# A change to a kernel

A Trainium2 kernel in raw Bass. Each change is traced through the code before it is run; then its result is given, and at the end why.

## The inputs

From the reference program:

~~~python
D_MODEL = 1024
BATCH = 1
SEQ = 256
DEPTH = 2
HEAD_DIM = 64
N_MIXERS = 2
MOBA_HEADS = 16
MOBA_BLOCK = 256
MOBA_TOPK = 3
MOBA_Q_CHUNK = 32
DIL_GROUPS = ((128, 1), (512, 4), (2048, 16))
DIL_HEADS_PER_GROUP = 4
DIL_HEADS = DIL_HEADS_PER_GROUP * len(DIL_GROUPS)
DIL_BLOCK = 128
D_FF = 4 * D_MODEL
ROPE_THETA = 10000.0
LN_EPS = 1e-5
DEEPNORM_ALPHA = (2.0 * DEPTH) ** 0.25
DEEPNORM_BETA = (8.0 * DEPTH) ** -0.25
N_LAYERS_A = (DEPTH + N_MIXERS - 1) // N_MIXERS
N_LAYERS_B = DEPTH // N_MIXERS
CONV_DIM = D_MODEL
CONV_KERNEL = 31
RET_QK_DIM = 256
RET_V_DIM = 512
RET_HEADS = D_MODEL // RET_QK_DIM
RET_QK_WIDTH = RET_HEADS * RET_QK_DIM
RET_V_WIDTH = RET_HEADS * RET_V_DIM
RET_CHUNK = 128
ROPE_BASE = 10000.0
N_BRANCHES = 2
IN_SIZES = (CONV_DIM, CONV_DIM, RET_QK_WIDTH, RET_QK_WIDTH, RET_V_WIDTH, RET_V_WIDTH, D_MODEL, D_MODEL)
IN_WIDTH = sum(IN_SIZES)
IN_SPLITS = tuple(int(s) for s in np.cumsum(IN_SIZES)[:-1])
D_FF_2 = 2816
N_EXPERTS = 8
def setup_inputs(seed=0):
    out = dict(first_inputs(seed))
    for name, value in second_inputs(seed + 1).items():
        if name != "x":
            out[name + "_2"] = value
    return out
def setup_inputs(seed=0):
    import zlib
    import numpy as np
    out = dict(_drawn_inputs(seed))
    spreads = {}
    factors = {'b_dw_2': 8.0, 'ln_conv_g_2': 22.118, 'ln_conv_b_2': 23.815}
    for name, (base, spread) in spreads.items():
        noise = np.random.default_rng([zlib.crc32(name.encode()), seed]).standard_normal(out[name].shape)
        drawn = base * np.exp(spread * noise) if base else spread * noise
        out[name] = __import__('jax').numpy.asarray(drawn.astype(out[name].dtype))
    for name, factor in factors.items():
        out[name] = (out[name] * factor).astype(out[name].dtype)
    return out
~~~

## The kernel

This version passes the check below. Parts that the changes do not touch are left out, as marked.

~~~python
from contextlib import ExitStack
import numpy as np
import concourse.bass as bass
from concourse import mybir
P = 128
S = 256
D = 1024
KT = D // P
TT = S // P
UNIT = 2048
RAWS = 4
HEAD = 64
HALF_HIDDEN = 2048
# ... lines 14 to 19 stand in the diff
TAPS = 31
ALPHA = float(4.0 ** 0.25)
EPS = 1e-5
# ... lines 23 to 27 left out
I32 = mybir.dt.int32
# ... lines 29 to 31 left out
AX = mybir.AxisListType
PCOL = {}
_n = 0
# ... lines 35 to 41 stand in the diff
NPAR = _n
ORDER = [("ada0", 24, "ada"), ("ada1", 24, "ada"),
         ("aqk", 8, "T"), ("av", 4, "N"), ("ao", 4, "T"),
# ... lines 45 to 56 left out
def plan():
# ... lines 58 to 61 left out
    for name, n, kind in ORDER:
        p = Phase()
        p.name, p.n, p.kind, p.g0, p.uses0 = name, n, kind, g, list(uses)
        p.moe = name in ("gu1", "dn1")
        p.g_e, p.uses_e = (33, eu) if p.moe else (0, [0] * RAWS)
        p.raw_back = None if prev_n is None else [
            min(prev_n - i for i in range(prev_n) if i % RAWS == s) if prev_n > s else RAWS for s in range(RAWS)]
# ... lines 69 to 75 stand in the diff
        ga = {"gu": n // 2, "pb": n, "pq": n, "pv": n, "pr": n, "pg": n}.get(name[:2], 0)
# ... lines 77 to 83 stand in the diff
        prev_n = n
        phases[name] = p
# ... lines 86 to 90 left out
PH, STREAM = plan()
TOTAL = PH["gu1"].g0 + 33 * EXPERTS
LOOKAHEAD = 2
def lin(const, *terms):
    for reg, k in terms:
        if k and not (isinstance(reg, int) and reg == 0):
            const = reg * k + const
    return const
def build(nc, wstream, xT, par, posb, consts, blockA, decay, outT):
    with ExitStack() as ctx:
        def sb(name, shape, dt=F32):
            return ctx.enter_context(nc.sbuf_tensor(name, shape, dt))
        def sem(name):
            return ctx.enter_context(nc.semaphore(name))
        raw = sb("raw", [P, RAWS, UNIT])
        wh = sb("wh", [P, 2, UNIT], F32R)
        wl = sb("wl", [P, 2, UNIT], F32R)
# ... lines 108 to 114 stand in the diff
        std = sb("std", [P, S])
        rstd = sb("rstd", [P, S])
# ... lines 117 to 120 left out
        st = sb("st", [P, 128])
        ix = sb("ix", [P, 16], U32)
        pos = sb("pos", [P, S], I32)
        work = sb("work", [P, 14592])
# ... lines 125 to 131 stand in the diff
        RG = view(work, 0, 4096, "p (j t) -> p j t", t=S)
        GC = view(work, 4096, 2048, "p (j t) -> p j t", t=S)
# ... lines 134 to 136 left out
        CV = view(work, 10480, 2048, "p (j t) -> p j t", t=S)
        SRC = view(work, 12528, 2048, "p (j t) -> p j t", t=S)
        ON = view(work, 8192, 4096, "p (h n d) -> p h n d", h=RET_HEADS, n=TT)
        RQ = view(ret, 0, 2048, "p (j t) -> p j t", t=S)
        RK = view(ret, 2048, 2048, "p (j t) -> p j t", t=S)
# ... lines 142 to 144 left out
        QK = view(work, 0, 4096, "p (j t) -> p j t", t=S)
        VN = view(work, 4096, 2048, "p (t c) -> p t c", t=TT)
        RC = view(work, 6144, 1024, "p (b c) -> p b c", b=2)
        SS = view(work, 7168, 3 * TRI, "p (g c) -> p g c", g=3)
        PT = view(work, 8320, 3 * TRI, "p (g c) -> p g c", g=3)
        MASK = view(work, 9472, 4 * TRI, "p (g c) -> p g c", g=4)
        COSA = work[:, 11008:11264]
        SINA = work[:, 11264:11520]
# ... lines 153 to 165 stand in the diff
        landed = [sem(f"raw_landed{s}") for s in range(RAWS)]
        hi_split = sem("hi_split")
        lo_split = sem("lo_split")
        consumed = sem("consumed")
        drained_act = sem("drained_act")
        drained_dve = sem("drained_dve")
        consts_in = sem("consts_in")
# ... lines 173 to 182 left out
        hf_ready = sem("hf_ready")
        mh_ready = sem("mh_ready")
        hidden_ready = sem("hidden_ready")
# ... lines 186 to 214 left out
        o_normed = sem("o_normed")
        g_turned = sem("g_turned")
# ... lines 217 to 226 stand in the diff
        c_act = sem("c_act")
        block = ctx.enter_context(nc.Block())
        def run_units(eng, ph, emit, ahead=LOOKAHEAD):
            nb = max((ph.n - ahead) // RAWS, 0)
            if nb > 1:
                with eng.Fori(0, nb) as b:
                    for s in range(RAWS):
                        emit(b, s)
# ... lines 235 to 240 stand in the diff
            if isinstance(b, int) and RAWS * b + s2 >= ph.n:
                i = RAWS * b + s2 - ph.n
                return ph.next, i // RAWS, i % RAWS, (e + 1 if ph.name == "dn1" else e)
            return ph, b + s2 // RAWS, s2 % RAWS, e
        def unit_no(ph, b, s, e, k=1, add=0):
            return lin(k * (ph.g0 + s) + add, (b, k * RAWS), (e, k * ph.g_e))
        @block.sync
        def _(sp):
            sp.dma_start(cs[:], consts).then_inc(consts_in, 16)
            sp.dma_start(pr[:], par).then_inc(par_in, 16)
            def stream(ph, e=0):
                def load(b, s, peeled):
                    if peeled and ph.raw_back is not None:
                        sp.wait_ge(lo_split, lin(2 * (ph.g0 - ph.raw_back[s] + 1), (e, 2 * ph.g_e)))
                    elif not peeled:
                        sp.wait_ge(lo_split, unit_no(ph, b, s, e, 2, -2 * RAWS + 2))
                    sp.dma_start(raw[:, s, :], wstream[unit_no(ph, b, s, e)]).then_inc(landed[s], 16)
                for s in range(min(RAWS, ph.n)):
                    load(0, s, True)
                nb = ph.n // RAWS
                if nb > 1:
                    with sp.Fori(1, nb) as b:
                        for s in range(RAWS):
# ... lines 264 to 280 stand in the diff
                    sp.dma_start(x[:], xT).then_inc(x_in, 16)
                    sp.dma_start(pos[:], posb).then_inc(pos_in, 16)
                    sp.dma_start(work[:, 9472:11520], blockA).then_inc(blocka_in, 16)
                if name[:2] == "pb":
                    sp.wait_ge(consumed, 2 * ph.g0)
                    sp.dma_start(ret[:, 8192:8192 + 1536], decay).then_inc(decay_in, 16)
            sp.wait_ge(final, 1)
            sp.dma_start(outT, x[:]).then_inc(out_done, 16)
            sp.wait_ge(out_done, 16)
        @block.scalar
        def _(act):
            A = nc.scalar.activation
# ... lines 293 to 303 left out
            def split_ahead(ph, b, s, e=0):
                split(*ahead_of(ph, b, s, e))
            def filled(ph, b, s, e=0):
                act.wait_ge(consumed, unit_no(ph, b, s, e, 2, 2))
            def columns(name, drain=None):
                ph = PH[name]
                if drain is not None and ph.dd0 > 4:
                    act.wait_ge(drained_dve, ph.dd0)
                def one(b, s):
                    split_ahead(ph, b, s)
                    if drain is not None:
                        filled(ph, b, s)
                        drain(lin(s, (b, RAWS)), ps[:, s, :]).then_inc(drained_act, 1)
                run_units(act, ph, one)
# ... lines 318 to 323 left out
            def layer_norm(src):
# ... lines 325 to 329 left out
                A(std[:], ps[:, 5, 0:S], ACT.Sqrt, bias=col("eps")).then_inc(ln_std, 1)
            nl = [0]
            def relu_phase(name):
                ph, n0 = PH[name], nl[0]
                nl[0] += ph.n
                def one(b, s):
                    split_ahead(ph, b, s)
                    filled(ph, b, s)
                    A(SG, ps[:, s, :], ACT.Relu).then_inc(nonlin, 1)
                    act.wait_ge(hf_ready, lin(n0 + s + 1, (b, RAWS)))
# ... lines 340 to 356 stand in the diff
            act.wait_ge(par_in, 16)
# ... lines 358 to 363 stand in the diff
            columns("ada1")
            act.wait_ge(trig_arg, 1)
            A(cosr[:], std[:], ACT.Sin)
            A(sinr[:], rstd[:], ACT.Sin).then_inc(trig_done, 1)
            def attention(groups, heads_of, g0, h0):
                G = len(heads_of(0))
                for i in range(groups):
                    act.wait_ge(mx_ready, g0 + i + 1)
# ... lines 372 to 419 left out
            for l in range(2):
# ... lines 421 to 431 left out
                for j in range(KT):
                    last = A(SRC[:, j, :], CV[:, j, :], ACT.Silu, bias=col(f"lnc_{l}b", j), scale=col(f"lnc_{l}g", j))
# ... lines 434 to 439 left out
                A(st[:, 80:88], st[:, 64:80].rearrange("p (i c) -> p i c", c=2)[:, :, 1], ACT.Sqrt,
                  bias=col("eps")).then_inc(ostd, 1)
                for i in range(8):
                    act.wait_ge(hf_ready, nl[0] + i + 1)
                    A(mh[:, 2 * i:2 * i + 2, :], RG[:, 2 * i:2 * i + 2, :], ACT.Copy).then_inc(mh_ready, 1)
# ... lines 445 to 447 left out
                xh_from(SRC)
                columns(f"wo{l}")
# ... lines 450 to 456 stand in the diff
                else:
# ... lines 458 to 469 stand in the diff
            steps = [0]
            def link(ins):
                steps[0] += 1
                ins.then_inc(pstep, 1)
                pool.wait_ge(pstep, steps[0])
            T2 = nc.gpsimd.tensor_tensor
            def rope_cos(ntiles, k0, act_total):
                pool.wait_ge(drained_act, act_total)
# ... lines 478 to 506 left out
        def _(dve):
            V = nc.vector
            steps = [0]
            def link(ins):
                steps[0] += 1
                ins.then_inc(vstep, 1)
                dve.wait_ge(vstep, steps[0])
# ... lines 514 to 521 left out
            def split_ahead(ph, b, s, e=0):
                split(*ahead_of(ph, b, s, e))
            def filled(ph, b, s, e=0):
                dve.wait_ge(consumed, unit_no(ph, b, s, e, 2, 2))
            def columns(name, drain=None, extra=None):
                ph = PH[name]
                if drain is not None and ph.da0 > 4:
                    dve.wait_ge(drained_act, ph.da0)
                def one(b, s):
                    split_ahead(ph, b, s)
                    if drain is not None:
                        filled(ph, b, s)
                        drain(b, s, ps[:, s, :]).then_inc(drained_dve, 1)
                    if extra is not None:
                        extra(lin(s, (b, RAWS)))
                run_units(dve, ph, one)
            def rows(name, drain):
                ph = PH[name]
                run_units(dve, ph, lambda b, s: split_ahead(ph, b, s))
                dve.wait_ge(consumed, 2 * (ph.g0 + ph.n))
                for m in range(KT):
                    drain(m, ps[:, m, 0:S]).then_inc(drained_dve, 1)
# ... lines 544 to 571 left out
            nl = [0, 4]
            def relu_phase(name):
                ph, n0, h0 = PH[name], nl[0], nl[1]
                nl[0] += ph.n
                nl[1] += ph.n
                def one(b, s):
                    split_ahead(ph, b, s)
                    i = lin(s, (b, RAWS))
                    dve.wait_ge(nonlin, lin(h0 + s + 1, (b, RAWS)))
                    if n0 or s or b:
                        dve.wait_ge(hidden_ready, lin(n0 + s, (b, RAWS)))
                    V.tensor_tensor(HF, SG, SG, ALU.mult).then_inc(hf_ready, 1)
                    dve.wait_ge(mh_ready, lin(n0 + s + 1, (b, RAWS)))
                    V.tensor_tensor(pair(ml, i), HF, pair(mh, i).bitcast(F32), ALU.subtract).then_inc(hidden_ready, 1)
# ... lines 586 to 605 stand in the diff
            split(PH["ada0"], 0, 1)
            for l in range(2):
                ph = PH[f"ada{l}"]
                av = ada[:, l, :].rearrange("p (i c) -> p i c", c=2)
# ... lines 610 to 615 left out
            dve.wait_ge(drained_dve, PH["aqk"].dd0)
# ... lines 617 to 621 left out
            link(V.tensor_scalar(cosr[:], cosr[:], col("invf"), None, ALU.mult))
# ... lines 623 to 708 left out
            for l in range(2):
# ... lines 710 to 721 left out
                def tap(i, wv=wv, base=base, l=l):
                    for j in range(KT):
# ... lines 724 to 726 left out
                        else:
                            dve.wait_ge(tap_done, lin(base + j + 1 - KT, (i, KT)))
                            ins = V.scalar_tensor_tensor(CV[:, j, :], U[:, j, bass.ds(i, S)],
# ... lines 730 to 785 left out
                def mix_out(b, s, bank, l=l):
                    i = lin(s, (b, RAWS))
                    for a in range(2):
                        last = gated_add(0)(2 * i + a, bank[:, a * S:a * S + S])
                    return last
                columns(f"wo{l}", mix_out)
                link(layer_norm(x[:], f"ln1_{l}g", f"ln1_{l}b"))
# ... lines 793 to 799 stand in the diff
                    link(layer_norm(x[:], "ln2_0g", "ln2_0b"))
                    modulate(1, 0).then_inc(src_ready, 1)
# ... lines 802 to 805 left out
                ixf = st[:, 16:32].rearrange("p (t c) -> p t c", t=2)
# ... lines 807 to 810 left out
                V.tensor_tensor(st[:, 32:34], mx[:, :, 1], mx[:, :, 0], ALU.subtract).then_inc(gap_ready, 1)
                dve.wait_ge(gap_exp, 1)
# ... lines 813 to 839 stand in the diff
                last.then_inc(ln_in, 1)
                layer_norm(x[:], "ln2_1g", "ln2_1b").then_inc(final, 1)
        @block.tensor
        def _(pe):
            mm = nc.tensor.matmul
            def three(out, w, m, start, stop):
                (w_h, w_l), (m_h, m_l) = w, m
                mm(out, w_l, m_h, start=start, stop=False)
                mm(out, w_h, m_l, start=False, stop=False)
# ... lines 849 to 855 stand in the diff
                    w_l = wl[:, s % 2, :].rearrange("p (m k c) -> p m k c", m=2, k=KT)
                    bank_free(b, s)
                    split_ready(ph, b, s, 0, e)
                    if kind == "N":
                        split_ready(ph, b, s, 1, e)
                        for t in range(TT):
                            for k in range(KT):
                                tok = slice(t * P, t * P + P)
                                o = ps[:, s, t * 256:t * 256 + 256].rearrange("p (a c) -> p a c", a=2)
                                mm(o, mll[:, k, tok], w_h[:, :, k, :], start=k == 0, stop=False)
                                mm(o, mhh[:, k, tok], w_l[:, :, k, :], start=False, stop=False)
# ... lines 867 to 881 stand in the diff
                def one(b, s):
                    w_h = wh[:, s % 2, :].rearrange("p (k m c) -> p k m c", k=2, m=KT)
                    w_l = wl[:, s % 2, :].rearrange("p (k m c) -> p k m c", k=2, m=KT)
                    need(b, s)
                    for kk in range(2):
                        split_ready(ph, b, s, kk, e)
                        kt = lin(2 * s + kk, (b, 2 * RAWS))
                        st0 = isinstance(b, int) and b == 0 and s == 0 and kk == 0
                        sp0 = isinstance(b, int) and RAWS * b + s == last_unit and kk == 1
                        for m in range(KT):
                            last = three(ps[:, m, 0:S], (w_h[:, kk, m, :], w_l[:, kk, m, :]),
                                         (mhh[:, kt, :], mll[:, kt, :]), st0, sp0)
                        last.then_inc(consumed, 1)
                for i in range(ph.n):
                    one(i // RAWS, i % RAWS)
# ... lines 897 to 904 left out
            def all_free(ph, e=0):
                pe.wait_ge(drained_act, lin(ph.da0, (e, ph.da_e)))
                pe.wait_ge(drained_dve, lin(ph.dd0, (e, ph.dd_e)))
# ... lines 908 to 1017 left out
            for l in range(2):
# ... lines 1019 to 1056 left out
                for i in range(8):
                    h, dd = i // 2, i % 2
                    pe.wait_ge(o_normed, 8 * l + 2 * h + 2)
                    for a in range(2):
                        for t in range(TT):
                            last = nc.tensor.transpose(
                                ps[:, i, a * S + t * P:a * S + t * P + P],
                                ON[:, h, t, (2 * dd + a) * P:(2 * dd + a) * P + P], ident)
                    last.then_inc(g_turned, 1)
                pe.wait_ge(hidden_ready, hid[0] + 8)
# ... lines 1067 to 1069 left out
                h0 = hid[0]
                hid[0] += 8
                rows(PH[f"ro{l}"], lambda b, s: None)
                moving_ready()
# ... lines 1074 to 1098 stand in the diff
                    for t in range(TT):
                        for k in range(KT):
# ... lines 1101 to 1117 stand in the diff
    return w.reshape(KT, P, n, 2, P).transpose(2, 1, 3, 0, 4).reshape(n, P, UNIT)
def row_units(w):
    n = w.shape[0] // 256
    return w.reshape(n, 2, P, D).transpose(0, 2, 1, 3).reshape(n, P, UNIT)
# ... lines 1122 to 1130 stand in the diff
            cs[64 * h + i, 2, 64 * h + 32 + i] = 1.0
    inv = (1.0 / (np.float32(10000.0) ** (np.arange(0, HEAD, 2, dtype=np.float32) / np.float32(HEAD)))).astype(np.float32)
    ang = (np.arange(S, dtype=np.float32)[:, None] * inv[None]).astype(np.float32)
    rows = np.arange(P) % 32
# ... lines 1135 to 1150 left out
    invf = (np.float32(10000.0) ** (-np.arange(P, dtype=np.float32) / np.float32(P))).astype(np.float32)
    return cs, block_a, decay, invf
def kernel(**inputs):
# ... lines 1154 to 1156 left out
    cs, block_a, decay, invf = shape_constants()
# ... lines 1158 to 1189 left out
        return np.stack([col_units(g), col_units(u)], axis=1).reshape(-1, P, UNIT)
# ... lines 1191 to 1197 left out
    def pcol(name, v):
        par[:, PCOL[name]:PCOL[name] + v.shape[1]] = v
# ... lines 1200 to 1202 left out
    for l in range(2):
# ... lines 1204 to 1206 left out
        pcol(f"bdw_{l}", feat(a["b_dw_2"][l]))
        pcol(f"bada_{l}", feat(a["b_ada_2"][l]))
# ... lines 1209 to 1215 stand in the diff
        "wstream": ws,
        "xT": np.ascontiguousarray(a["x"][0].reshape(S, KT, P).transpose(2, 1, 0)),
# ... lines 1218 to 1228 left out
~~~

## The check

Each version is built for the chip and then run in the instruction-level simulator with its race detector on. The run must end, and the outputs must be finite and agree with the reference within bounds. A version can fail by a data race, a semaphore race, a deadlock, NaN or inf, wrong values, a read of memory that it has not written, or a refusal by the build. The simulator fills memory that was never written with NaN and refuses most reads of bytes that still belong to an earlier tile.

## Change 1, to the kernel above

~~~diff
--- before.py
+++ after.py
@@ -14,6 +14,8 @@
 FF = 2816
 FT = FF // P
 EXPERTS = 8
+BLK = 128
+JOBS = 16
 RET_HEADS = 4
 RET_DK = 256
 RET_DV = 512
@@ -35,7 +37,7 @@
 for _name, _w in ([(f"lnA{i}{c}", KT) for i in range(4) for c in "gb"]
                   + [(f"ln{k}_{l}{c}", KT) for l in range(2) for k in ("c", "1", "2") for c in "gb"]
                   + [(f"bdw_{l}", KT) for l in range(2)] + [(f"bada_{l}", 48) for l in range(2)]
-                  + [("c", KT), ("invf", 1), ("iota8", 8), ("eps", 1), ("wr", 8 * EXPERTS)]
+                  + [("c", KT), ("invf", 1), ("iota", P), ("eps", 1), ("wr", 8 * EXPERTS)]
                   + [(f"wdw_{l}", KT * TAPS) for l in range(2)]):
     PCOL[_name] = _n
     _n += _w
@@ -69,7 +71,7 @@
         p.pair_back = None if prev_n is None else [
             min([prev_n - i for i in range(prev_n) if i % 2 == s]) for s in range(2)]
         if name == "gu1":
-            p.raw_back, p.pair_back = [1] * RAWS, [1, 1]
+            p.raw_back, p.pair_back = [3, 2, 1, 1], [1, 1]
         if prev_n == 3:
             p.raw_back = [3, 2, 1, 1]
         p.da0, p.dd0 = da, dd
@@ -77,7 +79,7 @@
         ga = n if name in ("aqk", "av", "bqk", "bv") else ga
         p.act_drains = ga
         p.dve_drains = {"R": 8, "relu": 0}.get(kind, n - ga)
-        p.da_e, p.dd_e = (11, 19) if p.moe else (0, 0)
+        p.da_e, p.dd_e = (11, 11) if p.moe else (0, 0)
         da, dd = da + p.act_drains, dd + p.dve_drains
         g += n
         uses = [a + b for a, b in zip(uses, slot_uses(n))]
@@ -108,7 +110,9 @@
         x = sb("x", [P, KT, S])
         xh = sb("xh", [P, KT, S], F32R)
         xl = sb("xl", [P, KT, S], F32R)
-        cs = sb("cs", [P, 3, P])
+        cs = sb("cs", [P, 4, P])
+        idr = sb("idr", [P, P], F32R)
+        ji = sb("ji", [P, JOBS + 1], I32)
         pr = sb("pr", [P, NPAR])
         cosr = sb("cosr", [P, S])
         sinr = sb("sinr", [P, S])
@@ -125,7 +129,14 @@
         with ExitStack() as hidden:
             mh = hidden.enter_context(nc.sbuf_tensor("mh", [P, FT, S], F32R))
             ml = hidden.enter_context(nc.sbuf_tensor("ml", [P, FT, S], F32R))
-        ret = sb("ret", [P, 11264])
+        with ExitStack() as mixer:
+            ret = mixer.enter_context(nc.sbuf_tensor("ret", [P, 11264], F32))
+        hnh = sb("hnh", [P, TT, D], F32R)
+        hnl = sb("hnl", [P, TT, D], F32R)
+        jmh = sb("jmh", [P, FT, BLK], F32R)
+        jml = sb("jml", [P, FT, BLK], F32R)
+        gx = sb("gx", [P, TT, BLK], F32R)
+        gt = sb("gt", [P, S], F32R)
         def view(buf, off, width, pat, **kw):
             return buf[:, off:off + width].rearrange(pat, **kw)
         ident, ones, swap = cs[:, 0, :], cs[:, 1, :], cs[:, 2, :]
@@ -153,13 +164,22 @@
         RT = work[:, 11520:12032]
         SG = work[:, 0:512]
         HF = work[:, 512:1024]
-        TMP = view(work, 1024, 512, "p (b c) -> p b c", b=2)
-        LG = view(work, 1536, 16, "p (t e) -> p t e", t=TT)
-        CMB = view(work, 1552, 16, "p (t e) -> p t e", t=TT)
-        CMB2 = view(work, 1568, 16, "p (t e) -> p t e", t=TT)
+        YF = work[:, 1024:2048]
+        LG = view(work, 2048, 16, "p (t e) -> p t e", t=TT)
+        CMB = view(work, 2064, 16, "p (t e) -> p t e", t=TT)
+        CMB2 = view(work, 2080, 16, "p (t e) -> p t e", t=TT)
+        SEL = view(work, 2096, 16, "p (t e) -> p t e", t=TT)
+        SEL2 = view(work, 2112, 16, "p (t e) -> p t e", t=TT)
+        POS = view(work, 2128, 16, "p (t e) -> p t e", t=TT)
+        CNT = work[:, 2144:2152]
+        CUM = view(work, 2152, 4 * 12, "p (i c) -> p i c", i=4)
+        EXPJ = work[:, 2200:2216]
+        STARTJ = work[:, 2216:2232]
+        PJ = view(work, 2232, 2 * JOBS, "p (t j) -> p t j", t=TT)
+        CJ = view(work, 2264, 2 * JOBS, "p (t j) -> p t j", t=TT)
+        WS = work[:, 2296:2297]
+        MJ = view(work, 2304, 4 * 8 * JOBS, "p (t e j) -> p t e j", t=4, e=EXPERTS)
         ACC = view(work, 4096, 2048, "p (j t) -> p j t", t=S)
-        CB = view(work, 6144, 2048, "p (e t) -> p e t", t=S)
-        BC = view(work, 8192, 2048, "p (c m) -> p c m", m=P)
         ps = ctx.enter_context(nc.psum_tensor("ps", [P, 8, 512], F32))
         def col(name, j=0, w=1):
             return pr[:, PCOL[name] + j:PCOL[name] + j + w]
@@ -217,10 +237,23 @@
         logits = sem("logits")
         gap_ready = sem("gap_ready")
         gap_exp = sem("gap_exp")
-        comb_ready = sem("comb_ready")
-        comb_spread = sem("comb_spread")
-        cb_ready = sem("cb_ready")
-        down_scaled = sem("down_scaled")
+        sel_ready = sem("sel_ready")
+        ranked = sem("ranked")
+        jobs_ready = sem("jobs_ready")
+        h_turned = sem("h_turned")
+        h_upper = sem("h_upper")
+        h_rest = sem("h_rest")
+        g_ready = sem("g_ready")
+        xg_filled = sem("xg_filled")
+        xg_hi = sem("xg_hi")
+        xg_lo = sem("xg_lo")
+        gt_filled = sem("gt_filled")
+        gt_copied = sem("gt_copied")
+        yf_done = sem("yf_done")
+        y_hi = sem("y_hi")
+        y_split = sem("y_split")
+        sc_filled = sem("sc_filled")
+        sc_added = sem("sc_added")
         ln_in = sem("ln_in")
         final = sem("final")
         u_ready = sem("u_ready")
@@ -235,6 +268,15 @@
             else:
                 nb = 0
             for i in range(nb * RAWS, ph.n):
+                emit(i // RAWS, i % RAWS)
+        def job_units(eng, ph, emit, middle):
+            for s in range(RAWS):
+                emit(0, s)
+            middle()
+            with eng.Fori(1, (ph.n - LOOKAHEAD) // RAWS) as b:
+                for s in range(RAWS):
+                    emit(b, s)
+            for i in range((ph.n - LOOKAHEAD) // RAWS * RAWS, ph.n):
                 emit(i // RAWS, i % RAWS)
         def ahead_of(ph, b, s, e):
             s2 = s + LOOKAHEAD
@@ -264,17 +306,38 @@
                             load(b, s, False)
                 for i in range(max(nb, 1) * RAWS, ph.n):
                     load(i // RAWS, i % RAWS, False)
+            def jobs(sp):
+                gu, dn = PH["gu1"], PH["dn1"]
+                def load(ph, b, s, j, expert):
+                    if isinstance(b, int) and b == 0:
+                        sp.wait_ge(lo_split, lin(2 * (ph.g0 - ph.raw_back[s] + 1), (j, 2 * ph.g_e)))
+                    else:
+                        sp.wait_ge(lo_split, unit_no(ph, b, s, j, 2, -2 * RAWS + 2))
+                    sp.dma_start(raw[:, s, :], wstream[unit_no(ph, b, s, expert)]).then_inc(landed[s], 16)
+                for s in range(LOOKAHEAD):
+                    load(gu, 0, s, 0, 0)
+                sp.wait_ge(jobs_ready, 1)
+                n_jobs = sp.value_load(ji[0:1, JOBS:JOBS + 1], min_val=EXPERTS, max_val=JOBS - 1)
+                with sp.Fori(0, n_jobs) as j:
+                    expert = sp.value_load(ji[0:1, bass.ds(j, 1)], min_val=0, max_val=EXPERTS - 1)
+                    for s in range(LOOKAHEAD, RAWS):
+                        load(gu, 0, s, j, expert)
+                    with sp.Fori(1, gu.n // RAWS) as b:
+                        for s in range(RAWS):
+                            load(gu, b, s, j, expert)
+                    for i in range(gu.n // RAWS * RAWS, gu.n):
+                        load(gu, i // RAWS, i % RAWS, j, expert)
+                    for i in range(dn.n):
+                        load(dn, i // RAWS, i % RAWS, j, expert)
+                    after = sp.value_load(ji[0:1, bass.ds(j + 1, 1)], min_val=0, max_val=EXPERTS)
+                    for s in range(LOOKAHEAD):
+                        load(gu, 0, s, j + 1, after)
             for name, _, _ in ORDER:
                 ph = PH[name]
                 if name == "dn1":
                     continue
                 if name == "gu1":
-                    with sp.Fori(0, EXPERTS) as e:
-                        stream(PH["gu1"], e)
-                        stream(PH["dn1"], e)
-                    for i in range(LOOKAHEAD):
-                        sp.wait_ge(lo_split, 2 * TOTAL)
-                        sp.dma_start(raw[:, i, :], wstream[TOTAL + i]).then_inc(landed[i], 16)
+                    jobs(sp)
                     continue
                 stream(ph)
                 if name == "ada0":
@@ -340,17 +403,18 @@
                     A(mh[:, :, :].rearrange("p (i a) t -> p i (a t)", a=2)[:, lin(s, (b, RAWS))], HF,
                       ACT.Copy).then_inc(mh_ready, 1)
                 run_units(act, ph, one)
-            def gate_phase(ph, n0, e=0):
+            def gate_unit(ph, n0, e=0, hidden=mh):
+                w = 2 * hidden.shape[2]
                 def one(b, s):
                     split_ahead(ph, b, s, e)
                     if s % 2 == 0:
                         filled(ph, b, s, e)
-                        A(SG, ps[:, s, :], ACT.Silu).then_inc(drained_act, 1)
+                        A(SG[:, 0:w], ps[:, s, 0:w], ACT.Silu).then_inc(drained_act, 1)
                     else:
                         act.wait_ge(hf_ready, lin(n0 + s // 2 + 1, (b, 2), (e, 11)))
-                        A(mh[:, :, :].rearrange("p (i a) t -> p i (a t)", a=2)[:, lin(s // 2, (b, 2))], HF,
+                        A(hidden[:, :, :].rearrange("p (i a) t -> p i (a t)", a=2)[:, lin(s // 2, (b, 2))], HF[:, 0:w],
                           ACT.Copy).then_inc(mh_ready, 1)
-                run_units(act, ph, one)
+                return one
             act.sem_inc(drained_act, 4)
             act.sem_inc(drained_dve, 4)
             act.sem_inc(nonlin, 4)
@@ -358,6 +422,8 @@
             A(cf[:], col("c", 0, KT).unsqueeze(2).broadcast_to([P, KT, 2]), ACT.Silu).then_inc(c_act, 1)
             act.wait_ge(c_act, 1)
             A(ch[:], cf[:], ACT.Copy).then_inc(c_act, 1)
+            act.wait_ge(consts_in, 16)
+            A(idr[:], ident, ACT.Copy)
             split(PH["ada0"], 0, 0)
             split(PH["ada0"], 0, 1)
             columns("ada0")
@@ -450,7 +516,7 @@
                 layer_norm(x[:])
                 xh_from(SRC)
                 if l == 0:
-                    gate_phase(PH["gu0"], nl[0])
+                    run_units(act, PH["gu0"], gate_unit(PH["gu0"], nl[0]))
                     nl[0] += 11
                     columns("dn0")
                     layer_norm(x[:])
@@ -458,12 +524,33 @@
                     act.wait_ge(gap_ready, 1)
                     A(st[:, 34:36], st[:, 32:34], ACT.Exp).then_inc(gap_exp, 1)
                     for i in range(4):
-                        act.wait_ge(comb_spread, i + 1)
-                        A(CB[:, 2 * i:2 * i + 2, :], ps[:, i, :], ACT.Copy).then_inc(cb_ready, 1)
-                    with act.Fori(0, EXPERTS) as e:
-                        gate_phase(PH["gu1"], nl[0], e)
-                        ph = PH["dn1"]
-                        run_units(act, ph, lambda b, s: split_ahead(ph, b, s, e))
+                        act.wait_ge(h_turned, i + 1)
+                        A(hnh[:, i // 2, i % 2 * 512:i % 2 * 512 + 512], ps[:, i, :], ACT.Copy).then_inc(h_upper, 1)
+                    act.sem_inc(yf_done, 1)
+                    def gathered(j):
+                        for q in range(4):
+                            act.wait_ge(xg_filled, lin(q + 1, (j, 4)))
+                            A(xh[:, 2 * q:2 * q + 2, 0:BLK],
+                              ps[:, 6 + q % 2, :].rearrange("p (k c t) -> p k c t", k=2, c=2)[:, :, 0, :],
+                              ACT.Copy).then_inc(xg_hi, 1)
+                    gathered(0)
+                    act.wait_ge(jobs_ready, 1)
+                    n_jobs = act.value_load(ji[0:1, JOBS:JOBS + 1], min_val=EXPERTS, max_val=JOBS - 1)
+                    gu, dn = PH["gu1"], PH["dn1"]
+                    with act.Fori(0, n_jobs) as j:
+                        one = gate_unit(gu, nl[0], j, jmh)
+                        def middle():
+                            act.wait_ge(gt_filled, j + 1)
+                            A(gt[:], ps[:, 6, 0:S], ACT.Copy)
+                            A(WS, ps[:, 6, S:S + 1], ACT.Copy).then_inc(gt_copied, 1)
+                        job_units(act, gu, one, middle)
+                        gathered(j + 1)
+                        run_units(act, dn, lambda b, s: split_ahead(dn, b, s, j))
+                        act.wait_ge(consumed, unit_no(dn, 0, dn.n, j, 2))
+                        act.wait_ge(gt_copied, j + 1)
+                        A(YF.rearrange("p (h c) -> p h c", h=2), ps[:, 4:6, :], ACT.Copy, scale=WS).then_inc(yf_done, 1)
+                        act.wait_ge(yf_done, j + 2)
+                        A(xh[:, :, BLK:2 * BLK], YF.rearrange("p (m c) -> p m c", m=KT), ACT.Copy).then_inc(y_hi, 1)
                     layer_norm(x[:])
         @block.gpsimd
         def _(pool):
@@ -586,20 +673,22 @@
                 run_units(dve, ph, one)
             def pair(t, i):
                 return t[:, :, :].rearrange("p (i a) t -> p i (a t)", a=2)[:, i]
-            def gate_phase(ph, n0, e=0):
+            def gate_unit(ph, n0, e=0, hidden=(mh, ml)):
+                hh, hl = hidden
+                w = 2 * hh.shape[2]
                 def one(b, s):
                     split_ahead(ph, b, s, e)
                     if s % 2 == 1:
                         filled(ph, b, s, e)
                         dve.wait_ge(drained_act, lin(ph.da0 + s // 2 + 1, (b, 2), (e, ph.da_e)))
                         dve.wait_ge(hidden_ready, lin(n0 + s // 2, (b, 2), (e, 11)))
-                        V.tensor_tensor(HF, SG, ps[:, s, :], ALU.mult).then_inc(hf_ready, 1)
+                        V.tensor_tensor(HF[:, 0:w], SG[:, 0:w], ps[:, s, 0:w], ALU.mult).then_inc(hf_ready, 1)
                         dve.wait_ge(mh_ready, lin(n0 + s // 2 + 1, (b, 2), (e, 11)))
                         i = lin(s // 2, (b, 2))
-                        V.tensor_tensor(pair(ml, i), HF, pair(mh, i).bitcast(F32),
+                        V.tensor_tensor(pair(hl, i), HF[:, 0:w], pair(hh, i).bitcast(F32),
                                         ALU.subtract).then_inc(hidden_ready, 1)
                         V.sem_inc(drained_dve, 1)
-                run_units(dve, ph, one)
+                return one
             dve.wait_ge(c_act, 2)
             V.tensor_tensor(cl[:], cf[:], ch[:].bitcast(F32), ALU.subtract).then_inc(moving, 1)
             split(PH["ada0"], 0, 0)
@@ -793,7 +882,7 @@
                 modulate(l, 1).then_inc(src_ready, 1)
                 rest_of(SRC)
                 if l == 0:
-                    gate_phase(PH["gu0"], nl[0])
+                    run_units(dve, PH["gu0"], gate_unit(PH["gu0"], nl[0]))
                     nl[0] += 11
                     link(V.tensor_scalar(x[:], x[:], ALPHA, None, ALU.mult))
                     rows("dn0", gated_add(1))
@@ -813,27 +902,88 @@
                 link(V.tensor_scalar(st[:, 36:38], st[:, 34:36], 1.0, None, ALU.add))
                 link(V.reciprocal(st[:, 38:40], st[:, 36:38]))
                 link(V.tensor_tensor(st[:, 40:42], st[:, 38:40], st[:, 34:36], ALU.mult))
+                i8, i16 = col("iota", 0, EXPERTS), col("iota", 0, JOBS)
                 for t in range(TT):
-                    V.tensor_scalar(CMB[:, t], col("iota8", 0, 8), ixf[:, t, 0:1], st[:, 38 + t:39 + t],
-                                    ALU.is_equal, ALU.mult)
-                    link(V.tensor_scalar(CMB2[:, t], col("iota8", 0, 8), ixf[:, t, 1:2], st[:, 40 + t:41 + t],
-                                         ALU.is_equal, ALU.mult))
-                link(V.tensor_tensor(CMB, CMB, CMB2, ALU.add))
-                V.tensor_copy(BC, CMB.rearrange("p t e -> p (t e)").unsqueeze(2).broadcast_to([P, 16, P])).then_inc(
-                    comb_ready, 1)
-                link(V.memset(ACC, 0.0))
-                dve.wait_ge(cb_ready, 4)
+                    V.tensor_scalar(SEL[:, t], i8, ixf[:, t, 0:1], None, ALU.is_equal)
+                    V.tensor_scalar(SEL2[:, t], i8, ixf[:, t, 1:2], None, ALU.is_equal)
+                    V.tensor_scalar(CMB[:, t], i8, ixf[:, t, 0:1], st[:, 38 + t:39 + t], ALU.is_equal, ALU.mult)
+                    link(V.tensor_scalar(CMB2[:, t], i8, ixf[:, t, 1:2], st[:, 40 + t:41 + t], ALU.is_equal, ALU.mult))
+                V.tensor_tensor(SEL, SEL, SEL2, ALU.add).then_inc(sel_ready, 1)
+                V.tensor_tensor(CMB, CMB, CMB2, ALU.add)
+                link(V.memset(CUM, 0.0))
+                dve.wait_ge(ranked, 1)
+                link(V.tensor_scalar(POS, ps[:, 5, 0:16].rearrange("p (t e) -> p t e", t=2), float(D), 1000.0,
+                                     ALU.mult, ALU.add))
+                link(V.tensor_tensor(POS, POS, SEL, ALU.mult))
+                V.tensor_scalar(POS, POS, -1000.0, None, ALU.add)
+                link(V.tensor_scalar(CNT, ps[:, 5, 16:24], float(BLK) / D, 1.0, ALU.is_gt, ALU.add))
+                link(V.tensor_copy(CUM[:, 0, 4:12], CNT))
+                for i, d in enumerate((1, 2, 4)):
+                    link(V.tensor_tensor(CUM[:, i + 1, 4:12], CUM[:, i, 4:12], CUM[:, i, 4 - d:12 - d], ALU.add))
+                cum = CUM[:, 3, 4:12]
+                for e in range(EXPERTS):
+                    V.tensor_scalar(MJ[:, 0, e], i16, cum[:, e:e + 1], None, ALU.is_ge)
+                    last = V.tensor_scalar(MJ[:, 1, e], i16, cum[:, e:e + 1], CNT[:, e:e + 1], ALU.is_ge, ALU.mult)
+                link(last)
+                V.tensor_reduce(EXPJ, MJ[:, 0].rearrange("p e j -> p j e"), AX.X, ALU.add)
+                link(V.tensor_reduce(STARTJ, MJ[:, 1].rearrange("p e j -> p j e"), AX.X, ALU.add))
+                V.tensor_copy(ji[:, JOBS:JOBS + 1], cum[:, 7:8])
+                V.tensor_copy(ji[:, 0:JOBS], EXPJ).then_inc(jobs_ready, 1)
+                link(V.tensor_tensor(STARTJ, i16, STARTJ, ALU.subtract))
+                for e in range(EXPERTS):
+                    for t in range(TT):
+                        V.tensor_scalar(MJ[:, t, e], EXPJ, float(e), POS[:, t, e:e + 1], ALU.is_equal, ALU.mult)
+                        last = V.tensor_scalar(MJ[:, 2 + t, e], EXPJ, float(e), CMB[:, t, e:e + 1], ALU.is_equal, ALU.mult)
+                link(last)
+                V.tensor_reduce(PJ, MJ[:, 0:2].rearrange("p t e j -> p t j e"), AX.X, ALU.add)
+                link(V.tensor_reduce(CJ, MJ[:, 2:4].rearrange("p t e j -> p t j e"), AX.X, ALU.add))
+                for t in range(TT):
+                    last = V.scalar_tensor_tensor(PJ[:, t], STARTJ, -float(BLK), PJ[:, t], ALU.mult, ALU.add)
+                link(last)
+                for i in range(4):
+                    dve.wait_ge(h_upper, i + 1)
+                    c = slice(i % 2 * 512, i % 2 * 512 + 512)
+                    V.tensor_tensor(hnl[:, i // 2, c], ps[:, i, :], hnh[:, i // 2, c].bitcast(F32),
+                                    ALU.subtract).then_inc(h_rest, 1)
+                def gather_matrix(j):
+                    for t in range(TT):
+                        last = V.tensor_scalar(gx[:, t, :], col("iota", 0, BLK), PJ[:, t, bass.ds(j, 1)], None,
+                                               ALU.is_equal)
+                    last.then_inc(g_ready, 1)
+                def gathered(j):
+                    for q in range(4):
+                        dve.wait_ge(xg_filled, lin(q + 1, (j, 4)))
+                        V.tensor_copy(xl[:, 2 * q:2 * q + 2, 0:BLK],
+                                      ps[:, 6 + q % 2, :].rearrange("p (k c t) -> p k c t", k=2, c=2)[:, :, 1, :]
+                                      ).then_inc(xg_lo, 1)
+                def add_scattered(j):
+                    av = ACC.rearrange("p (q a) t -> p q (a t)", a=2)
+                    for q in range(4):
+                        dve.wait_ge(sc_filled, lin(q + 1, (j, 4)))
+                        V.tensor_tensor(av[:, q], av[:, q], ps[:, 6 + q % 2, :], ALU.add).then_inc(sc_added, 1)
+                gather_matrix(0)
+                V.memset(ACC, 0.0)
+                V.memset(gt[:].bitcast(F32), 0.0)
+                V.memset(xh[:, :, BLK:2 * BLK].bitcast(F32), 0.0)
+                V.memset(xl[:, :, BLK:2 * BLK].bitcast(F32), 0.0).then_inc(y_split, 1)
+                gathered(0)
                 n0 = nl[0]
-                with dve.Fori(0, EXPERTS) as e:
-                    gate_phase(PH["gu1"], n0, e)
-                    ph = PH["dn1"]
-                    run_units(dve, ph, lambda b, s: split_ahead(ph, b, s, e))
-                    dve.wait_ge(consumed, lin(2 * (ph.g0 + ph.n), (e, 2 * ph.g_e)))
-                    for m in range(KT):
-                        V.tensor_tensor(TMP[:, m % 2, :], ps[:, m, 0:S], CB[:, e, :], ALU.mult).then_inc(down_scaled, 1)
-                        dve.wait_ge(down_scaled, lin(m + 1, (e, KT)))
-                        V.tensor_tensor(ACC[:, m, :], ACC[:, m, :], TMP[:, m % 2, :], ALU.add).then_inc(drained_dve, 1)
-                dve.wait_ge(drained_dve, PH["gu1"].dd0 + 19 * EXPERTS)
+                n_jobs = dve.value_load(ji[0:1, JOBS:JOBS + 1], min_val=EXPERTS, max_val=JOBS - 1)
+                gu, dn = PH["gu1"], PH["dn1"]
+                with dve.Fori(0, n_jobs) as j:
+                    one = gate_unit(gu, n0, j, (jmh, jml))
+                    def middle():
+                        add_scattered(j)
+                        dve.wait_ge(gt_filled, j + 1)
+                        gather_matrix(j + 1)
+                    job_units(dve, gu, one, middle)
+                    gathered(j + 1)
+                    run_units(dve, dn, lambda b, s: split_ahead(dn, b, s, j))
+                    dve.wait_ge(y_hi, j + 1)
+                    V.tensor_tensor(xl[:, :, BLK:2 * BLK], YF.rearrange("p (m c) -> p m c", m=KT),
+                                    xh[:, :, BLK:2 * BLK].bitcast(F32), ALU.subtract).then_inc(y_split, 1)
+                add_scattered(n_jobs)
+                dve.wait_ge(sc_added, n_jobs * 4 + 4)
                 link(V.tensor_scalar(x[:], x[:], ALPHA, None, ALU.mult))
                 for m in range(KT):
                     last = gated_add(1)(m, ACC[:, m, :])
@@ -849,7 +999,7 @@
                 return mm(out, w_h, m_h, start=False, stop=stop)
             def split_ready(ph, b, s, half, e):
                 pe.wait_ge(lo_split, unit_no(ph, b, s, e, 2, half + 1))
-            def columns(ph, kind, bank_free, e=0, moving_op=None):
+            def columns(ph, kind, bank_free, e=0, moving_op=None, middle=None):
                 mhh, mll = moving_op or (xh, xl)
                 def one(b, s):
                     w_h = wh[:, s % 2, :].rearrange("p (m k c) -> p m k c", m=2, k=KT)
@@ -867,15 +1017,18 @@
                                 last = mm(o, mhh[:, k, tok], w_h[:, :, k, :], start=False, stop=k == KT - 1)
                         last.then_inc(consumed, 2)
                         return
-                    n = mhh.shape[2]
+                    n = mhh.shape[2] if middle is None else BLK
                     for m in range(2):
                         if m:
                             split_ready(ph, b, s, 1, e)
                         for k in range(KT):
                             last = three(ps[:, s, m * n:m * n + n], (w_h[:, m, k, :], w_l[:, m, k, :]),
-                                         (mhh[:, k, :], mll[:, k, :]), k == 0, k == KT - 1)
+                                         (mhh[:, k, 0:n], mll[:, k, 0:n]), k == 0, k == KT - 1)
                         last.then_inc(consumed, 1)
-                run_units(pe, ph, one, 0)
+                if middle is not None:
+                    job_units(pe, ph, one, middle)
+                else:
+                    run_units(pe, ph, one, 0)
             def rows(ph, need, first_k=0, e=0, hidden=True):
                 mhh, mll = (mh, ml) if hidden else (xh, xl)
                 last_unit = ph.n - 1
@@ -1074,25 +1227,21 @@
                 proj(f"wo{l}", by_dve)
                 layer_norm(x, drained_dve, dve_after(f"wo{l}"))
                 moving_ready()
-                def gate_up(ph, e=0):
-                    if not ph.moe:
-                        all_free(ph)
+                def gate_banks(ph, e=0):
                     def bank(b, s):
-                        if ph.moe and s == 0:
-                            pe.wait_ge(drained_dve, lin(ph.dd0, (b, 1), (e, ph.dd_e)))
                         if isinstance(b, int) and b == 0:
                             return
                         if s % 2 == 0:
                             pe.wait_ge(drained_act, lin(ph.da0 + s // 2 - 1, (b, 2), (e, ph.da_e)))
                         else:
                             pe.wait_ge(drained_dve, lin(ph.dd0 + s // 2 - 1, (b, 2), (e, ph.dd_e)))
-                    columns(ph, "T", bank, e)
-                def down(ph, h0, e=0):
-                    all_free(ph, e)
-                    rows(ph, lambda b, s: pe.wait_ge(hidden_ready, lin(h0 + RAWS * b + s + 1, (e, 11))), e=e)
+                    return bank
                 if l == 0:
-                    gate_up(PH["gu0"])
-                    down(PH["dn0"], hid[0])
+                    all_free(PH["gu0"])
+                    columns(PH["gu0"], "T", gate_banks(PH["gu0"]))
+                    all_free(PH["dn0"])
+                    h0 = hid[0]
+                    rows(PH["dn0"], lambda b, s: pe.wait_ge(hidden_ready, h0 + RAWS * b + s + 1))
                     hid[0] += 11
                     layer_norm(x, drained_dve, dve_after("dn0"))
                 else:
@@ -1101,17 +1250,81 @@
                             last = mm(ps[:, 6, 8 * t:8 * t + 8], SRC[:, k, t * P:t * P + P],
                                       pr[:, PCOL["wr"] + 8 * k:PCOL["wr"] + 8 * k + 8], start=k == 0, stop=k == KT - 1)
                     last.then_inc(logits, 1)
-                    pe.wait_ge(comb_ready, 1)
-                    for q in range(4):
-                        for a in range(2):
+                    all_free(PH["gu1"])
+                    for i in range(4):
+                        for c in range(4):
+                            last = nc.tensor.transpose(ps[:, i, c * P:c * P + P],
+                                                       SRC[:, i % 2 * 4 + c, i // 2 * P:i // 2 * P + P], ident)
+                        last.then_inc(h_turned, 1)
+                    tri = cs[:, 3, :]
+                    pe.wait_ge(sel_ready, 1)
+                    mm(ps[:, 5, 0:8], tri, SEL[:, 0], start=True, stop=True)
+                    mm(ps[:, 5, 8:16], ones, SEL[:, 0], start=True, stop=False)
+                    mm(ps[:, 5, 8:16], tri, SEL[:, 1], start=False, stop=True)
+                    mm(ps[:, 5, 16:24], ones, SEL[:, 0], start=True, stop=False)
+                    mm(ps[:, 5, 16:24], ones, SEL[:, 1], start=False, stop=True).then_inc(ranked, 1)
+                    def gather(j):
+                        pe.wait_ge(g_ready, j + 1)
+                        for q in range(4):
+                            if q >= 2:
+                                pe.wait_ge(xg_hi, lin(q - 1, (j, 4)))
+                                pe.wait_ge(xg_lo, lin(q - 1, (j, 4)))
+                            for a in range(2):
+                                f = slice((2 * q + a) * P, (2 * q + a) * P + P)
+                                for c, h_ in enumerate((hnh, hnl)):
+                                    o = ps[:, 6 + q % 2, (2 * a + c) * P:(2 * a + c) * P + P]
+                                    mm(o, h_[:, 0, f], gx[:, 0, :], start=True, stop=False)
+                                    last = mm(o, h_[:, 1, f], gx[:, 1, :], start=False, stop=True)
+                            last.then_inc(xg_filled, 1)
+                    def scatter(j):
+                        pe.wait_ge(y_split, j + 1)
+                        for q in range(4):
+                            if q >= 2:
+                                pe.wait_ge(sc_added, lin(q - 1, (j, 4)))
+                            for a in range(2):
+                                o = ps[:, 6 + q % 2, a * S:a * S + S]
+                                mm(o, xh[:, 2 * q + a, BLK:2 * BLK], gt[:], start=True, stop=False)
+                                last = mm(o, xl[:, 2 * q + a, BLK:2 * BLK], gt[:], start=False, stop=True)
+                            last.then_inc(sc_filled, 1)
+                    pe.wait_ge(h_rest, 4)
+                    gather(0)
+                    pe.wait_ge(jobs_ready, 1)
+                    n_jobs = pe.value_load(ji[0:1, JOBS:JOBS + 1], min_val=EXPERTS, max_val=JOBS - 1)
+                    gu, dn = PH["gu1"], PH["dn1"]
+                    h0 = hid[0]
+                    with pe.Fori(0, n_jobs) as j:
+                        pe.wait_ge(xg_hi, lin(4, (j, 4)))
+                        pe.wait_ge(xg_lo, lin(4, (j, 4)))
+                        def middle():
+                            scatter(j)
+                            pe.wait_ge(sc_added, lin(3, (j, 4)))
                             for t in range(TT):
-                                last = mm(ps[:, q, a * S + t * P:a * S + t * P + P], BC[:, 8 * t + 2 * q + a, :], ident,
-                                          start=True, stop=True)
-                        last.then_inc(comb_spread, 1)
-                    pe.wait_ge(cb_ready, 4)
-                    with pe.Fori(0, EXPERTS) as e:
-                        gate_up(PH["gu1"], e)
-                        down(PH["dn1"], hid[0], e)
+                                mm(ps[:, 6, t * P:t * P + P], gx[:, t, :], idr[:], start=True, stop=True)
+                            for t in range(TT):
+                                last = mm(ps[:, 6, S:S + 1], gx[:, t, :].bitcast(F32), CJ[:, t, bass.ds(j, 1)],
+                                          start=t == 0, stop=t == TT - 1)
+                            last.then_inc(gt_filled, 1)
+                        columns(gu, "T", gate_banks(gu, j), j, middle=middle)
+                        pe.wait_ge(gt_copied, j + 1)
+                        pe.wait_ge(sc_added, lin(4, (j, 4)))
+                        gather(j + 1)
+                        pe.wait_ge(yf_done, j + 1)
+                        for i in range(dn.n):
+                            b, s = i // RAWS, i % RAWS
+                            w_h = wh[:, s % 2, :].rearrange("p (k h c) -> p k h c", k=2, h=2)
+                            w_l = wl[:, s % 2, :].rearrange("p (k h c) -> p k h c", k=2, h=2)
+                            pe.wait_ge(hidden_ready, lin(h0 + i + 1, (j, 11)))
+                            for kk in range(2):
+                                split_ready(dn, b, s, kk, j)
+                                kt = 2 * i + kk
+                                first, final_k = kt == 0, kt == FT - 1
+                                for h in range(2):
+                                    o = ps[:, 4 + h, :]
+                                    mm(o, jml[:, kt, :], w_h[:, kk, h, :], start=first, stop=False)
+                                    mm(o, jmh[:, kt, :], w_l[:, kk, h, :], start=False, stop=False)
+                                    last = mm(o, jmh[:, kt, :], w_h[:, kk, h, :], start=False, stop=final_k)
+                                last.then_inc(consumed, 1)
+                    scatter(n_jobs)
                     layer_norm(x, ln_in, 1)
 def col_units(w):
     n = w.shape[1] // 256
@@ -1122,9 +1335,10 @@
 def feat(v):
     return v.reshape(-1, P).T
 def shape_constants():
-    cs = np.zeros((P, 3, P), np.float32)
+    cs = np.zeros((P, 4, P), np.float32)
     cs[:, 0] = np.eye(P)
     cs[:, 1] = 1.0 / D
+    cs[:, 3] = np.triu(np.ones((P, P)), 1) / D
     for h in range(2):
         for i in range(32):
             cs[64 * h + 32 + i, 2, 64 * h + i] = -1.0
@@ -1209,7 +1423,7 @@
         pcol(f"wdw_{l}", a["w_dw_2"][l].reshape(TAPS, KT, P).transpose(2, 1, 0).reshape(P, KT * TAPS))
     pcol("c", feat(a["c_2"][0]))
     pcol("invf", invf[:, None])
-    pcol("iota8", np.tile(np.arange(8, dtype=np.float32), (P, 1)))
+    pcol("iota", np.tile(np.arange(P, dtype=np.float32), (P, 1)))
     pcol("eps", np.full((P, 1), EPS, np.float32))
     pcol("wr", a["moe_w_router_2"][0].reshape(KT, P, EXPERTS).transpose(1, 0, 2).reshape(P, KT * EXPERTS))
     arrays = {
~~~

### Trace

1. Hunks in order.
 - Constants: BLK=128, JOBS=16. `iota8` (8 columns) becomes `iota` (128 columns).
 - Plan: gu1 `raw_back` [3,2,1,1]; `dd_e` 19 to 11.
 - SBUF: `cs` gains a fourth slab; new `idr`, `ji`; `ret` is scoped; `hnh, hnl, jmh, jml, gx, gt` reuse its bytes. `work` gets new views YF, SEL, POS, CUM, MJ and others.
 - Semaphores: four removed, seventeen added. New helper `job_units`.
 - SP: `jobs`, with expert numbers loaded from `ji`.
 - ACT: `gate_unit`, `idr` copy, job loop. DVE: routing arithmetic and job loop.
 - PE: h transposes, ranks in bank 5, gather and scatter in banks 6 and 7, down projection in banks 4 and 5.
 - Host: `cs[:, 3]` is a strict upper triangle over D.

2. Space. The region under `mh`/`ml` is 2*22*256*4 = 45056 bytes; `ret` is 11264*4 = 45056. The new group is 8192+8192+11264+11264+1024+1024 = 40960, inside it. Printed total: raw 32768, wh+wl 32768, x/xh/xl 24576, cs 2048, idr 512, ji 68, pr 970*4 = 3880, cosr/sinr/std/rstd 4096, st/ix/pos 1600, work 58368, overlay 45056, giving 205740. The usable space is about 208 KiB, leaving about 7,000 bytes for omitted lines 117 to 120. Those hold the small `ada`, `cf`, `ch`, `cl`; their exact sum is not printed.

3. `work` views. YF 1024:2048, LG 2048, POS to 2144, CNT to 2152, CUM to 2200, EXPJ, STARTJ to 2232, PJ to 2264, CJ to 2296, WS 2296, MJ 2304:2816, ACC 4096:6144. None overlap, and SRC at 12528 stays whole for the transposes.

4. Are the ranks right? `mm(ps[:, 5, 0:8], tri, SEL[:, 0]` gives the sum over p<i, over 1024; token half 1 adds `ones`. POS = (rank+1000)*SEL-1000, so an unselected token is -1000. CNT is 1 or 2. CUM doubles with d=1,2,4 over four zero pads, an inclusive prefix sum. EXPJ[j] counts cum<=j. With counts (200,100,...), CNT=(2,1,...), EXPJ=(0,0,1,...), STARTJ at j=1 becomes 1, and PJ = POS-128. Correct. With 512 selections at most 3 experts exceed 128, so n_jobs is 8 to 11. `ji[n_jobs]` is 8, within `max_val=EXPERTS`, and the stream index is TOTAL+i, which the removed code loaded too.

5. DVE dependences. The Trainium skill's VectorE page warns that the DRAIN does not make a same-engine read-after-write safe. SEL, CMB, POS, CNT, each CUM row, MJ, EXPJ/STARTJ, CJ and PJ each have a `link` on that or a later instruction before use. `dve.value_load(ji...)` comes after several such links. Before MJ is rewritten, both reductions are behind `link(V.tensor_reduce(STARTJ`. No gap is visible.

6. Stream counts. One job has gu 22 units and dn 11: 66 increments of `consumed`, matching `g_e`=33. SP loads units 0,1 before the loop, then 2,3, 4..19, 20,21, dn 0..10, and units 0,1 of job j+1. At job 0 the predecessor is wo1 with 4 units: slots 0,1 need units 4 and 3 back, and waiting on 3 and 2 back is stronger. Later, dn's units 8, 9, 10, 7 occupy the slots, needing 3,2,1,4; [3,2,1,1] is again sufficient. Expert 0 for job 0 holds since every CNT is at least 1.

7. Could SP's wait for `jobs_ready` deadlock? Before it, ACT and DVE split only units 0,1 of gu1, both loaded. Units 2,3 are split inside gu steps 0,1, after routing. Routing needs transposes and ranks, neither using the weight stream. It closes. In a job, `gathered(j + 1)` precedes the dn steps, but dn 0,1 are split at gu steps 20,21, and PE's `gather(j + 1)` needs `gt_copied`, `sc_added` and `g_ready` from middles already passed, and at q>=2 `xg_hi` and `xg_lo` from the copies of its own q-2. No cycle.

8. Gate banks. At b=2, s=0 the wait is da0+3+11j: the unit at b=1, s=0 is ACT drain 3. At s=1 the DVE count is likewise 3. Trips b=0 wait for nothing, but PE's previous dn waited through `hidden_ready` h0+11 of that job, after every reader of banks 0 to 3. For job 0, `all_free(PH["gu1"])` and `h_rest` 4 cover them.

9. SG/HF/jmh. ACT waits `hf_ready` at the odd unit before the next SG; DVE waits `mh_ready` before the remainder. ACT rewrites jmh only after job j+1's unit 1 is `consumed`, past all dn matmuls of job j. The Trainium skill states that MATMULs complete in program order.

10. Banks 6 and 7 between PE and readers. Gather waits `xg_hi` and `xg_lo` at q>=2; scatter waits `sc_added`; the gt matmuls wait 4j+3, the reader of scatter q=2 in bank 6. The next gather waits `gt_copied` j+1 and `sc_added` 4j+4. The last scatter waits `y_split` n_jobs+1, which follows both `gathered` readers. Each accumulation group in a bank ends before another `start=True`, so cleared bits hurt nothing.

11. ACT against DVE in one bank? In `gathered`, ACT copies slice `[:, :, 0, :]` and DVE slice `[:, :, 1, :]` of bank 6+q%2, and both wait only `xg_filled` 4j+q+1. Nothing orders these reads. The Trainium skill's PSUM page says ScalarE-read with VectorE-read in one bank × quadrant raises `PSUM_COLLISION` on silicon, even at disjoint columns. As memory accesses they are two reads of different bytes, with no write. The check is a simulator run with a race detector; whether it flags read against read in a bank is not shown. This remains open. The h copies avoid it: DVE waits `h_upper` per bank.

12. gt, gx, YF, xh. gx is rewritten after `gt_filled` j+1, past both its readers. gt is rewritten after the scatter using its old value, in PE order. ACT writes YF after dn j is consumed, and PE had waited `y_split` j+1, past DVE's last YF read. The upper half of xh is written after that same scatter. Before the first scatter gt and both upper halves are zeroed, under `y_split` 1. `yf_done` starts at 1 and ACT waits j+2, its own copy; PE waits j+1. WS has the wait on `gt_copied`.

13. Arithmetic of a job. Gather gives [feature, slot], hi and lo. Down gives [slot, feature] in two 512-column banks, scaled per slot by WS. Scatter multiplies by the 0/1 gt into [feature, token]. Job n_jobs gathers a finite unused column (PJ=0). ACC across jobs is ordered by the ACT/DVE handshakes between middles; its initial memset by `y_split` then `sc_filled`.

14. Operands. PE reads f32r with f32r, and fp32 with fp32 through `gx[:, t, :].bitcast(F32)`. DVE takes one PSUM input per instruction, and two pointer scalars share fp32. `idr` is written early by ACT after `consts_in`; later ACT increments order it before PE's use.

15. Forecast: counts, slots and routing agree, and no unordered write was found. The riskiest new accesses are gx and bank 6 in the middle, closed by `gt_filled` and `pe.wait_ge(sc_added, lin(3, (j, 4)))`. The one live doubt is step 11's read pair, which would count as a bank conflict if the check treats it so. A pass is more likely.

Verdict before the run: it passes the check (chance of passing: 69 in 100).

### Result

The version failed with a data race.

~~~text
PsumBankConflict: PSUM bank conflict (core 0): Activation READ(ps) and the earlier DVE READ(ps) both use PSUM bank 6, partitions 0-31, and nothing orders them: the earlier instruction is DVE instruction #1819 and engine Activation is only synchronized with DVE instructions through #1814.
Prior Instruction I-7012 : DVE TensorCopy wait:S[xg_filled]>=1 out=[dt.float32r@xl_set:[[2048, 128], [256, 2], [1, 128]]] in=[dt.float32@ps_set+3200:[[4096, 128], [256, 2], [1, 128]]]  update:S[xg_lo]++1
Current Instruction I-3104 : ACT Activation wait:S[xg_filled]>=1 out=[dt.float32r@xh_set:[[2048, 128], [256, 2], [1, 128]]] in=[dt.float32@ps_set+3072:[[4096, 128], [256, 2], [1, 128]], 0, 1, 0] func=ActivationFunctionType.Copy  update:S[xg_hi]++1
~~~

## Trying a fix

Step 11 found this fault: the ACT read at `ps_set+3072`, updating `xg_hi`, and the DVE read at `ps_set+3200`, updating `xg_lo`, share bank 6 after only `xg_filled`>=1. DVE must also wait for `xg_hi`; this orders banks 6 and 7 in every job.

~~~diff
--- before.py
+++ after.py
@@ -954,4 +954,5 @@
                     for q in range(4):
                         dve.wait_ge(xg_filled, lin(q + 1, (j, 4)))
+                        dve.wait_ge(xg_hi, lin(q + 1, (j, 4)))
                         V.tensor_copy(xl[:, 2 * q:2 * q + 2, 0:BLK],
                                       ps[:, 6 + q % 2, :].rearrange("p (k c t) -> p k c t", k=2, c=2)[:, :, 1, :]
~~~

Copy q of job j is increment 4j+q+1 of `xg_hi`, so the DVE read follows the ACT read of its bank. PE already waits for both counts before refilling at q>=2, which orders the next ACT read. Inside `gathered` ACT waits for DVE only through PE, whose wait on `xg_lo` before refilling at q>=2 is for the copy of q-2, so no cycle appears, and no space is added. The remaining risk is a later fault in the job loops that the first stop hid. Chance of passing: 77 in 100.

The patched version passed the check.

The pass confirms that the handshake orders each ACT and DVE read pair and that no second fault stops the check; the patched version was not run on a chip. The patch cures the fault. It gives up the overlap of the two reads of one bank, while ACT may still read the next bank beside DVE. Making ACT wait for `xg_lo` instead would order the same pair.

## Why change 1 failed

The PSUM page that step 11 cites decides the case: two engines may not access one bank × quadrant at once, reads against reads and disjoint columns included. The message enforces the same rule.

Before the change the expert loop had no gather, and ACT alone copied the banks filled under `comb_spread`.

A chip would be harmed if the reads overlap: that page reports `PSUM_COLLISION` and wrong data for colliding readers (not run for this kernel).

The trace in hindsight. Step 11 reached the right pair, bank, wait and rule, then left it open: "As memory accesses they are two reads of different bytes, with no write." The check as printed does not say that its race detector looks only at bytes, and the page that the step cited counts such reads as a collision. That rule, with no order between the two reads, was ground enough to forecast a failure.

The same step noted the contrast that showed the remedy: the h copies have `dve.wait_ge(h_upper, i + 1)` between the ACT and DVE reads of one bank. The patched version puts the like wait on `xg_hi` into `gathered`. Step 15 weighed a pair that is unordered on every trip as a mere doubt and forecast a pass.

Step 10 checked banks 6 and 7 only between PE and the readers; its counts hold and serve the patched version unchanged, but the readers against each other were the missing half. The recounts in steps 2, 4 and 6 (205740 bytes, 8 to 11 jobs, the slot distances) stand.

To carry over. When a change lets ACT and DVE each evacuate part of a PSUM bank after the same PE semaphore, look for a wait between the two engines by bank × quadrant: disjoint columns and read-only access do not make the pair safe.
